# A change to a kernel

A Trainium2 kernel in raw Bass. Each change is traced through the code before it is run; then its result is given, and at the end why.

## The inputs

From the reference program:

~~~python
D_MODEL = 1024
BATCH = 1
SEQ = 256
DEPTH = 1
HEAD_DIM = 64
DILATED_GROUPS = ((128, 1), (512, 4), (2048, 16))
N_DIL = len(DILATED_GROUPS)
HEADS_PER_GROUP = 8
N_ATTN_HEADS = N_DIL * HEADS_PER_GROUP
ATTN_WIDTH = N_ATTN_HEADS * HEAD_DIM
ATTN_OUT_WIDTH = HEADS_PER_GROUP * HEAD_DIM
ATTN_BLOCK = 128
N_REL_BUCKETS = 32
REL_MAX_DISTANCE = 2048
D_INNER = 2 * D_MODEL
SSM_HEAD_DIM = 64
N_SSM_HEADS = D_INNER // SSM_HEAD_DIM
N_SSM_GROUPS = 4
HEADS_PER_SSM_GROUP = N_SSM_HEADS // N_SSM_GROUPS
D_STATE = 128
CONV_WIDTH = 4
SSD_CHUNK = 128
XBC_WIDTH = D_INNER + 2 * N_SSM_GROUPS * D_STATE
N_BRANCHES = 2
D_FF = -(-8 * D_MODEL // (3 * 256)) * 256
IN_PROJ_WIDTH = 3 * ATTN_WIDTH + D_INNER + XBC_WIDTH + N_SSM_HEADS + N_BRANCHES * D_MODEL
EPS = 1e-6
DEPTH_2 = 4
GRID_W = 64
CTX_LEN = 256
N_MIXERS = 3
D_FF_2 = 4 * D_MODEL
GLA_HEADS = 4
GLA_KEY_DIM = D_MODEL // 2
GLA_VAL_DIM = D_MODEL
GLA_DK = GLA_KEY_DIM // GLA_HEADS
GLA_DV = GLA_VAL_DIM // GLA_HEADS
def setup_inputs(seed=0):
    out = dict(first_inputs(seed))
    for name, value in second_inputs(seed + 1).items():
        if name != "x":
            out[name + "_2"] = value
    return out
def setup_inputs(seed=0):
    import zlib
    import numpy as np
    out = dict(_drawn_inputs(seed))
    spreads = {}
    factors = {'norm1_w': 2.782,
     'conv_b': 3.427,
     'ssm_norm_w': 4.72,
     'norm2_w': 3.795,
     'g_norm_mix_2': 5.091,
     'g_norm_mlp_2': 3.401,
     'gla_b_g_2': 4.261,
     'gla_g_head_2': 8.0,
     'conv_b_pw1_2': 43.289,
     'conv_b_dw_2': 37.326,
     'conv_ln_g_2': 43.538,
     'conv_ln_b_2': 178.795,
     'conv_b_pw2_2': 64.0,
     'attn_g_q_2': 28.379,
     'attn_g_k_2': 25.991,
     'd_skip': 2.9}
    for name, (base, spread) in spreads.items():
        noise = np.random.default_rng([zlib.crc32(name.encode()), seed]).standard_normal(out[name].shape)
        drawn = base * np.exp(spread * noise) if base else spread * noise
        out[name] = __import__('jax').numpy.asarray(drawn.astype(out[name].dtype))
    for name, factor in factors.items():
        out[name] = (out[name] * factor).astype(out[name].dtype)
    return out
~~~

## The kernel

This version passes the check below. Parts that the changes do not touch are left out, as marked.

~~~python
from contextlib import ExitStack
import numpy as np
import concourse.bass as bass
from concourse import mybir
F32 = mybir.dt.float32
F32R = mybir.dt.float32r
ALU = mybir.AluOpType
ACT = mybir.ActivationFunctionType
AX = mybir.AxisListType
P = 128
D = 1024
KC = D // P
S = 256
T2 = 2 * S
# ... lines 15 to 17 left out
RAW = 4
SPL = 2
MODU = 24
GAPM = 6
HD = 64
GROUP_HEADS = 8
DILATIONS = (1, 4, 16)
NG = len(DILATIONS)
BUCKETS = 32
# ... lines 27 to 29 left out
DI = 2 * D
SSM_HEADS = DI // HD
SSM_G = 4
NST = 128
XBC = DI + 2 * SSM_G * NST
FF = 2816
FC = FF // P
XC = XBC // P
LAYERS = 4
FF2 = 4 * D
GH = 4
DV = 256
GCH = 64
# ... lines 43 to 48 left out
    at, n = {}, 0
    for name, w in items:
        at[name] = (n, w)
        n += w
    return at, n
VEC, NVEC = layout([
# ... lines 55 to 59 left out
CST, NCST = layout([("ident", P), ("ones", P), ("tri", P), ("blocks", P), ("causal", GCH), ("anticausal", GCH),
# ... lines 61 to 88 left out
    rel = np.zeros((BUCKETS, 384 + NG * 384), np.float32)
# ... lines 90 to 107 left out
class Role:
    def __init__(self, eng, sems):
        self.eng, self.sems, self.n = eng, sems, {}
    def value(self, key):
        return self.n.get(key, 0)
    def next(self, name, k=1, key=None):
        key = key or "w " + name
        self.n[key] = self.n.get(key, 0) + k
        return self.sems[name], self.value(key)
    def made(self, name, k=1):
        self.n["m " + name] = self.n.get("m " + name, 0) + k
        return self.sems[name], k
    def answered(self, made, taken):
        return self.sems[taken], self.value("m " + made)
    def own(self, name):
        return self.sems[name], self.value("m " + name)
SEMS = (["raw_loaded%d" % i for i in range(RAW)] + [
    "first_loaded", "params_loaded", "tables_loaded", "x_loaded", "ctx_loaded", "first_summed", "rel_table", "rel_stored", "rel_loaded0", "rel_loaded1", "wg2_loaded",
    "rope_loaded", "result_ready", "stored",
# ... lines 127 to 133 stand in the diff
    "spread_ready", "gap_ready", "decay_ready", "spread_exp", "mix_ready", "y_ready", "y_taken",
    "zg_ready", "z_ready", "zlog_ready", "cum_ready", "expb_ready", "gaps_ready", "kd_exp", "kd_ready",
# ... lines 136 to 139 left out
def unit_plan():
    u = []
    def run(what, n):
        u.extend((what, k) for k in range(n))
# ... lines 144 to 153 stand in the diff
    for p, n in enumerate((8, 8, 6)):
        run(("ffn_in", p), n)
# ... lines 156 to 174 left out
    ring = []
# ... lines 176 to 190 left out
def mod_beside(what, k):
# ... lines 192 to 195 left out
    if isinstance(what, tuple) and isinstance(what[0], tuple) and what[0][1] < LAYERS - 1 and what[1] < 2:
        (kind, layer), p = what
        n = 8 * p + (4 if kind == "mlp_out" else 0) + k
# ... lines 199 to 204 stand in the diff
    split = [p for p, (what, k) in enumerate(ring) if not is_mod(what)]
    plain = [p for p, (what, k) in enumerate(ring) if is_mod(what)]
    at = {}
# ... lines 208 to 214 left out
def place(nc, ctx):
    b = Buffers()
    def sb(stack, name, shape, dt=F32):
        return stack.enter_context(nc.sbuf_tensor(name, shape, dt))
    b.vec = sb(ctx, "vec", [P, NVEC])
    b.cst = sb(ctx, "cst", [P, NCST])
    b.raw = [sb(ctx, f"raw{i}", [P, KC, UC]) for i in range(RAW)]
    b.whi = [sb(ctx, f"whi{i}", [P, KC, UC], F32R) for i in range(SPL)]
    b.wlo = [sb(ctx, f"wlo{i}", [P, KC, UC], F32R) for i in range(SPL)]
    b.x = sb(ctx, "x", [P, KC, T2])
    b.part = [sb(ctx, f"part{i}", [P, T2]) for i in range(4)]
    b.rstd = sb(ctx, "rstd", [P, T2])
    b.cond = sb(ctx, "cond", [P, KC, 32])
    b.modrow = sb(ctx, "modrow", [P, UC])
    b.mod = [sb(ctx, f"mod{i}", [P, 2 * MODC]) for i in range(2)]
    b.modg = [sb(ctx, f"modg{i}", [P, 2 * KC * 2]) for i in range(2)]
    b.sg = [sb(ctx, f"sg{i}", [P, T2]) for i in range(2)]
# ... lines 232 to 251 stand in the diff
            b.xdt = sb(st, "xdt", [P, 2, DI])
            b.dt = sb(st, "dt", [P, 8, 2, SSM_HEADS])
# ... lines 254 to 259 left out
            b.big = [sb(st, f"big{n}", [P, DI // P, S], F32R) for n in ("hi", "lo")]
            b.ssm_out = sb(st, "ssm_branch_out", [P, KC, S])
    b.xn = [sb(ctx, f"xn{n}", [P, KC, T2], F32R) for n in ("hi", "lo")]
    with ExitStack() as st:
        b.hid = [sb(st, f"hid{n}", [P, KC, T2], F32R) for n in ("hi", "lo")]
# ... lines 265 to 271 left out
        two = lambda name, shape: [[sb(st, f"{name}{i}{j}", shape) for j in range(2)] for i in range(2)]
# ... lines 273 to 282 left out
    with ExitStack() as st:
# ... lines 284 to 287 left out
        b.pt = [[sb(st, f"pt{i}{j}", [P, 4, P]) for j in range(2)] for i in range(2)]
# ... lines 289 to 294 stand in the diff
    return b.gqk[:, GH + h, :].rearrange("p (a t) -> p a t", t=P) if d else b.kdt0[h % 2][:]
# ... lines 296 to 300 left out
PAIR_STEPS = [(j, qt) for j in range(QH // 2) for qt in (0, 2, 1, 3)]
SCORE_BANKS, TURNED_BANKS, VALUE_BANKS = ((0, 1), (6, 7)), (4, 5), (2, 3)
def loads(nc, b, dram, R, sp):
# ... lines 304 to 306 left out
    sp.dma_start(b.cst[:, o:o + w], dram["cst"][:, o:o + w]).then_inc(R.sems["first_loaded"], 16)
    sp.dma_start(b.vec[:, 0:KC], dram["vec"][:, 0:KC]).then_inc(R.sems["first_loaded"], 16)
    wall, ring = dram["wall"], dram["ring"]
    split, plain, at = places(ring)
    for pos in range(len(ring)):
        if pos >= RAW:
            before = pos - RAW
            if is_mod(ring[before][0]):
                sp.wait_ge(R.sems["mod_rows"], plain.index(before) + 1)
            else:
                sp.wait_ge(R.sems["lo_ready"], split.index(before) + 1)
        sp.dma_start(b.raw[pos % RAW][:].rearrange("p k n -> p (k n)"), wall[pos]) \
            .then_inc(R.sems[f"raw_loaded{pos % RAW}"], 16)
        if pos == 1:
            sp.dma_start(b.vec[:, KC:NVEC], dram["vec"][:, KC:NVEC]).then_inc(R.sems["params_loaded"], 16)
            sp.dma_start(b.cst[:, 0:o], dram["cst"][:, 0:o]).then_inc(R.sems["params_loaded"], 16)
            sp.dma_start(b.cst[:, o + w:NCST], dram["cst"][:, o + w:NCST]).then_inc(R.sems["params_loaded"], 16)
# ... lines 324 to 329 stand in the diff
    sp.wait_ge(R.sems["stored"], 16)
def products(nc, b, R, pe, ring):
    mm = nc.tensor.matmul
    g = {"chunks": 0, "unit": 0, "norms": 0, "mods": 0}
    split, plain, at = places(ring)
    bank = b.bank
    cst = lambda name: b.cst[:, CST[name][0]:CST[name][0] + CST[name][1]]
    ident, ones, tri = cst("ident"), cst("ones"), cst("tri")
    def three(out, w, x, first, last):
        (wh, wl), (xh, xl) = w, x
        mm(out, wh, xh, start=first, stop=False)
        mm(out, wh, xl, start=False, stop=False)
        return mm(out, wl, xh, start=False, stop=last)
    def unit(x, t, kc=KC, k0=0, tokens_out=False, fresh=False, single=False,
# ... lines 344 to 346 left out
        for c in range(1 if single else 2):
# ... lines 348 to 357 left out
            else:
                tiles = t // P // 2
# ... lines 360 to 374 left out
            pe.wait_ge(R.sems["chunk_taken"], g["chunks"] - 1)
# ... lines 376 to 384 left out
    def mods(layer, n, bank_of_sums, first):
        for _ in range(n):
            m = g["mods"]
            pos = plain[m]
# ... lines 389 to 401 left out
    def mod_sums(m, layer, bank_of_sums, first):
        pe.wait_ge(R.sems["mod_rows_taken"], m + 1)
        for c in range(2):
            o = UC + 4 * (m - MODU * layer - first) + 2 * c
            last = mm(bank_of_sums[:, o:o + 2], b.modrow[:, c * P:(c + 1) * P], cst("strips"), start=True, stop=True)
        last.then_inc(*R.made("mod_ready"))
    def stage(n, x, t, fresh=False, beside=None, between=None, **kw):
        for k in range(n):
            what, number = ring[split[g["unit"]]]
            unit(x, t, fresh=fresh and k == 0, between=between and (lambda: between(k)), **kw)
            if beside:
# ... lines 413 to 421 stand in the diff
        g["norms"] += 1
# ... lines 423 to 425 left out
        mm(bank[4][:, 0:t], ones, b.part[(n - 1) % 2][:, 0:t], start=False, stop=True).then_inc(*R.made("sum_ready"))
# ... lines 427 to 432 left out
    stage(6, b.xn1, S, fresh=True)
# ... lines 434 to 436 left out
    for gr in range(NG):
        last = mm(bank[(4, 6, 7)[gr]][0:GROUP_HEADS, 0:384], b.relb[:, gr * GROUP_HEADS:(gr + 1) * GROUP_HEADS],
                  b.rel[:, 0:384], start=True, stop=True)
# ... lines 440 to 501 stand in the diff
        mm(bank[6][:, ct * 64:ct * 64 + 32], tri, b.dt[:, 2, ct, :], start=True, stop=True)
# ... lines 503 to 509 stand in the diff
    for gr in range(SSM_G):
# ... lines 511 to 513 left out
    pe.wait_ge(*R.next("state_taken", SSM_G))
    spread = [5, 6]
    def spread_sums(n):
        ct, quad = n // 8, n % 8
# ... lines 518 to 526 left out
    for ct in range(2):
# ... lines 528 to 535 stand in the diff
            n = ct * 8 + quad
            if quad < 7:
                spread_sums(n + 1)
            pe.wait_ge(*R.next("mix_ready"))
            if n >= 2:
                pe.wait_ge(*R.next("y_taken"))
            for h in range(4):
# ... lines 543 to 546 left out
                if ct:
                    last = mm(out, b.state1[:, head // 8, (head % 8) * HD:(head % 8 + 1) * HD],
# ... lines 549 to 555 stand in the diff
    stage(4, b.big, S, k0=KC, fresh=True)
    stage(8, b.xn1, S)
    stage(4, b.big, S, fresh=True)
    norm_sum(S)
    for p, n in enumerate((8, 8, 6)):
        stage(n, b.xn1, S, fresh=(p == 0))
        stage(4, b.big, S, kc=n, fresh=True)
# ... lines 563 to 587 left out
        def turn(h, c, tiles, out):
            for tt in tiles:
                last = nc.tensor.transpose(out[:, tt * P:(tt + 1) * P], b.go[:, tt, c * P:(c + 1) * P], ident)
            last.then_inc(*R.made("ot_ready"))
# ... lines 592 to 598 left out
        stage(1, b.xn, T2, fresh=True, single=True)
        pe.wait_ge(R.sems["chunk_taken"], 2 * at[("gla_qk", i // 3)])
        stage(4, b.xn, T2, beside=first_gates)
        stage(4, b.xn, T2, tokens_out=True, beside=first_weights)
        for _ in slow_unit(b.xn, t):
            pass
        pe.wait_ge(R.sems["chunk_taken"], 2 * at[("gla_r", i // 3)])
# ... lines 606 to 663 left out
        pe.wait_ge(R.sems["chunk_taken"], 2 * at[("gla_out", i // 3)])
        stage(4, b.xn, t, fresh=True)
    def conv():
        def depthwise(k):
            pe.wait_ge(R.sems["chunk_taken"], 2 * (at["pw1"] + k + 1))
# ... lines 669 to 689 left out
        stage(8, b.xn, T2, fresh=True, between=join_before, beside=depthwise_before)
# ... lines 691 to 697 left out
        stage(4, b.xn, T2, fresh=True)
# ... lines 699 to 730 left out
        def turn(n):
            tiles = 4 if PAIR_STEPS[n][1] < 2 else 2
            for odd in range(2):
                pe.wait_ge(*R.next("diag_ready"))
                if n:
                    pe.wait_ge(*R.next("turned_taken"))
                for i in range(tiles):
                    last = mm(bank[TURNED_BANKS[odd]][:, i * P:(i + 1) * P],
                              b.prob[n % 2][odd][:, i * P:(i + 1) * P], b.diag[n % 2][odd][:], start=True, stop=True)
                last.then_inc(*R.made("turned_ready"))
        def values(n):
            j, qt = PAIR_STEPS[n]
            tiles = range(4) if qt < 2 else range(2, 4)
            pe.wait_ge(R.sems["turned_taken"], turned_before + 2 * (n + 1))
            if n % 4 == 0 and j >= 2:
                pe.wait_ge(R.sems["part_lo"], parts_before + j - 1)
            for i, kt in enumerate(tiles):
                for odd in range(2):
                    base = HD * odd
                    last = mm(bank[VALUE_BANKS[j % 2]][base:base + HD, qt * P:(qt + 1) * P],
                              b.av[:, kt, (j // 2) * HD:(j // 2 + 1) * HD], b.pt[n % 2][odd][:, i, :],
                              start=(i == 0), stop=(i == len(tiles) - 1))
            last.then_inc(*R.made("values_ready"))
        stage(2, b.xn, T2, fresh=True, beside=heads_before)
        stage(1, b.xn, T2, tokens_out=True, beside=lambda k: heads_before(2))
        stage(4, b.xn, T2, beside=lambda k: heads_before(3 + k))
        pe.wait_ge(R.sems["chunk_taken"], 2 * at["att_out"])
# ... lines 758 to 775 left out
        stage(4, b.xn, T2, fresh=True)
# ... lines 777 to 797 left out
def splits_and_functions(nc, b, R, act, ring):
    fn = nc.scalar.activation
    g = {"unit": 0, "taken": 0, "part": 0}
    blocks, plain, at = places(ring)
    bank = b.bank
    def tables():
        nc.scalar.preload_act_table_set("natural_log_exp_and_others")
    def split():
        u = g["unit"]
        pos = blocks[u]
        act.wait_ge(R.sems[f"raw_loaded{pos % RAW}"], 16 * (pos // RAW + 1))
        if u >= SPL:
            act.wait_ge(*R.next("chunk_ready", 2, "hl_free"))
        nc.scalar.copy(b.whi[u % SPL][:], b.raw[pos % RAW][:]).then_inc(*R.made("hi_ready"))
        g["unit"] += 1
    def part(dst, src=None, width=None, by_chunk=None):
        if by_chunk is None:
            act.wait_ge(*R.next("part_ready"))
        else:
            act.wait_ge(R.sems["chunk_taken"], by_chunk)
        src = b.part[g["part"] % 4][:, 0:width] if src is None else src
        nc.scalar.copy(dst, src).then_inc(*R.made("part_hi"))
        g["part"] += 1
    def chunk():
        act.wait_ge(*R.next("chunk_ready", 1, "evac"))
    def room():
        act.wait_ge(R.sems["chunk_taken"], R.value("evac") + (-2))
    def stage(n, body=None, last=False):
        for k in range(n):
            if not (last and k == n - 1):
                split()
            if body is None:
                R.n["evac"] = R.n.get("evac", 0) + 2
            else:
                body(k)
            g["taken"] += 1
    def bank_of(c):
        return bank[2 * (g["taken"] % SPL) + c]
# ... lines 836 to 839 left out
    def squares(src, t, n=KC):
        act.wait_ge(*R.next("norm_input"))
        act.wait_ge(R.sems["part_lo"], R.value("m part_hi"))
        for c in range(n):
            square(c, src(c), t)
# ... lines 845 to 848 left out
                act.wait_ge(R.sems["chunk_taken"], R.value("evac"))
                square(2 * k + c, b.x[:, 2 * k + c, 0:t], t)
        return body
    def rstd(t, width):
# ... lines 853 to 865 left out
    act.wait_ge(R.sems["dve_step"], 1)
    act.wait_ge(R.sems["x_loaded"], 16)
    for c in range(KC):
        if c >= 4:
            act.wait_ge(*R.next("first_summed"))
        fn(b.part[c % 4][:, 0:S], b.x[:, c, 0:S], ACT.Square).then_inc(*R.made("square_ready"))
    rstd_of(S, D)
    split()
    for c in range(KC):
        part(b.xn1[0][:, c, :], width=S)
    act.wait_ge(R.sems["params_loaded"], 48)
# ... lines 877 to 898 stand in the diff
            n, w, bias = 2 * (k % 2) + c, VEC["conv_w"][0] + 4 * (2 * k + c) + 3, VEC["conv_b"][0] + 2 * k + c
            chunk()
# ... lines 901 to 918 left out
    fn(ab, ab, ACT.Exp, scale=-1.0).then_inc(*R.made("act_step"))
    act.wait_ge(*R.own("act_step"))
    fn(ab, ab, ACT.Ln, bias=1.0).then_inc(*R.made("dt_log"))
    act.wait_ge(*R.next("toend_in"))
    fn(b.dt[:, 6, 0, :], b.dt[:, 6, 0, :], ACT.Exp).then_inc(*R.made("toend_exp"))
    for n in range(16):
        act.wait_ge(*R.next("gap_ready"))
        fn(b.gap[n % 2][:], b.gap[n % 2][:], ACT.Exp).then_inc(*R.made("decay_ready"))
        if n >= 8:
            fn(b.part[n % 2][:], bank[5 + n % 2][:], ACT.Exp).then_inc(*R.made("spread_exp"))
    def gates(k):
        for c in range(2):
# ... lines 931 to 939 stand in the diff
    stage(8)
# ... lines 941 to 960 left out
    def operand_parts(i, which, t):
        for c in range(KC):
            act.wait_ge(*R.next("part_ready"))
            p = b.part[g["part"] % 4]
            for s in range(t // S):
                o, sc, sh = s * S, 2 * (which * KC + c) + s, 2 * (3 * which * KC + c) + s
                fn(p[:, o:o + S], p[:, o:o + S], ACT.Identity, scale=b.modg[i % 2][:, sc:sc + 1],
                   bias=b.mod[i % 2][:, sh:sh + 1]).then_inc(*R.made("act_step"))
# ... lines 969 to 1109 left out
                act.wait_ge(R.sems["chunk_taken"], R.value("evac"))
# ... lines 1111 to 1113 left out
        def exponent(n):
            nk = T2 if PAIR_STEPS[n][1] < 2 else S
            act.wait_ge(*R.next("neg_max"))
            for odd in range(2):
                col = 2 * (n % 2) + odd
                fn(b.prob[n % 2][odd][:, 0:nk], bank[SCORE_BANKS[n % 2][odd]][:, 0:nk], ACT.Exp,
                   bias=b.small[:, 20 + col:21 + col], scale=HD ** -0.5,
                   accum_out=b.small[:, 24 + col:25 + col]).then_inc(*R.made("exp_ready"))
# ... lines 1122 to 1167 left out
def halves_and_mixes(nc, b, R, pool, ring, dram):
    tt = nc.gpsimd.tensor_tensor
    g = {"part": 0}
    split, plain, at = places(ring)
    def part(hi, lo, src=None, width=None):
        pool.wait_ge(*R.next("part_hi"))
        src = b.part[g["part"] % 4][:, 0:width] if src is None else src
        tt(lo, src, hi, ALU.subtract).then_inc(*R.made("part_lo"))
        g["part"] += 1
# ... lines 1177 to 1188 left out
    def parts(n, pair, t):
# ... lines 1190 to 1192 left out
    parts(KC, b.xn1, S)
    pool.wait_ge(R.sems["rel_table"], 1)
# ... lines 1195 to 1209 stand in the diff
        last = tt(b.gap[n % 2][:], b.gap[n % 2][:], b.cbm[:, gr:gr + 1, :].to_broadcast([P, 4, P]), ALU.mult)
        if ct:
# ... lines 1212 to 1218 stand in the diff
        for c in range(4 * gr, 4 * gr + 4):
            part(b.big[0][:, c, 0:S], b.big[1][:, c, 0:S], width=S)
# ... lines 1221 to 1231 left out
            pool.wait_ge(R.sems["chunk_taken"], 2 * at[("gla_g1", i // 3)])
# ... lines 1233 to 1251 left out
            pool.wait_ge(R.sems["chunk_taken"], 2 * at["att_k"] + 2)
# ... lines 1253 to 1258 left out
def vectors(nc, b, R, dve, ring):
    ttn, sct, stt, cp = nc.vector.tensor_tensor, nc.vector.tensor_scalar, nc.vector.scalar_tensor_tensor, \
        nc.vector.tensor_copy
    g = {"unit": 0, "taken": 0, "part": 0, "rows": 0}
    blocks, plain, at = places(ring)
    bank = b.bank
    def vec(name, c=0, w=1):
        o = VEC[name][0]
        if isinstance(c, int):
            return b.vec[:, o + c:o + c + w]
        return b.vec[:, bass.ds(c + o, w)]
    def cst(name):
        return b.cst[:, CST[name][0]:CST[name][0] + CST[name][1]]
    def at_chunk(buf, c):
        if isinstance(c, int):
            return buf[:, c, :]
        return buf[:, bass.ds(c, 1), :].rearrange("p a t -> p (a t)")
    def step(ins):
        ins.then_inc(*R.made("dve_step"))
        dve.wait_ge(*R.own("dve_step"))
    def split():
        u = g["unit"]
        dve.wait_ge(*R.next("hi_ready"))
        ttn(b.wlo[u % SPL][:], b.raw[blocks[u] % RAW][:], b.whi[u % SPL][:], ALU.subtract).then_inc(*R.made("lo_ready"))
        g["unit"] += 1
    def part(width):
        if g["part"] >= 4:
            dve.wait_ge(*R.next("part_lo"))
        g["part"] += 1
        return b.part[(g["part"] - 1) % 4][:, 0:width]
# ... lines 1289 to 1291 left out
    def chunk():
        dve.wait_ge(*R.next("chunk_ready"))
    def bank_of(c):
        return bank[2 * (g["taken"] % SPL) + c]
    def stage(n, body, last=False):
        for k in range(n):
            if not (last and k == n - 1):
                split()
            what, number = ring[blocks[g["taken"]]]
            body(k)
            g["taken"] += 1
# ... lines 1303 to 1311 stand in the diff
        if m:
            dve.wait_ge(R.sems["mod_ready"], m)
        cp(b.modrow[:], bank_of_rows[:, 0:UC]).then_inc(*R.made("mod_rows_taken"))
        g["rows"] += 1
    def take_mods(layer, k, n, sums):
        dve.wait_ge(R.sems["mod_ready"], MODU * layer + k + n)
        m = b.mod[layer % 2][:].rearrange("p (m s) -> p m s", s=2)
        ttn(m[:, 2 * k:2 * (k + n), :], sums[:, UC + 4 * k:UC + 4 * (k + n)].rearrange("p (m s) -> p m s", s=2),
            vec("b_mod", layer * MODC + 2 * k, 2 * n).unsqueeze(2).to_broadcast([P, 2 * n, 2]), ALU.add) \
            .then_inc(*R.made("mod_taken"))
        if k + n == MODU:
            dve.wait_ge(*R.own("mod_taken"))
            for which, name in enumerate(("g_mix", "g_mlp")):
                sc = m[:, (1 + 3 * which) * KC:(2 + 3 * which) * KC, :]
                stt(b.modg[layer % 2][:].rearrange("p (n c s) -> p n c s", n=2, s=2)[:, which, :, :], sc, 1.0,
                    vec(name, layer * KC, KC).unsqueeze(2).to_broadcast([P, KC, 2]), ALU.add, ALU.mult) \
                    .then_inc(*R.made("dve_step"))
            dve.wait_ge(*R.own("dve_step"))
# ... lines 1330 to 1366 left out
    stage(6, take_to(b.qk, S, reverse=True))
    dve.wait_ge(*R.next("rel_rows"))
    for gr in range(NG):
        last = ttn(b.reltab[:, gr, :], bank[(4, 6, 7)[gr]][0:GROUP_HEADS, 0:384],
                   b.rel[0:GROUP_HEADS, 384 * (gr + 1):384 * (gr + 2)], ALU.add)
    last.then_inc(*R.made("rel_table"))
    stage(6, take_to(b.qk, S, off=12))
    def take_v(k):
        for c in range(2):
            chunk()
            dst = b.v[:, c, k * UC:(k + 1) * UC] if isinstance(k, int) else b.v[:, c, bass.ds(k * UC, UC)]
# ... lines 1378 to 1425 stand in the diff
    def conv4(k):
        for tap in range(3):
            for c in range(2):
                n, ch = 2 * (k % 2) + c, 2 * k + c
# ... lines 1430 to 1432 left out
                elif tap == 1:
                    dve.wait_ge(R.sems["chunk_taken"], R.value("m chunk_taken") + (c - 1))
                else:
                    dve.wait_ge(R.sems["dve_step"], R.value("m dve_step") + (c - 1))
                ins = stt(b.cacc[n][:], b.cin[n][:, tap:tap + S], vec("conv_w", ch * 4 + tap), b.cacc[n][:],
                          ALU.mult, ALU.add)
                ins.then_inc(*R.made(("chunk_taken", "dve_step", "conv_ready")[tap]))
        if k:
            conv_out(k - 1)
# ... lines 1442 to 1449 stand in the diff
        for c in range(2):
# ... lines 1451 to 1454 left out
    dve.wait_ge(*R.own("chunk_taken"))
    lin, ab = b.dt[:, 0, :, :], b.dt[:, 1, :, :]
    stt(ab, lin, -1.0, lin, ALU.mult, ALU.max).then_inc(*R.made("dt_abs"))
    dve.wait_ge(*R.next("dt_log"))
    step(stt(b.dt[:, 3, :, :], lin, 0.0, ab, ALU.max, ALU.add))
    for ct in range(2):
        last = stt(b.dt[:, 2, ct, :], b.dt[:, 3, ct, :], -1.0, b.dt[:, 7, 0, :], ALU.mult, ALU.mult)
    last.then_inc(*R.made("dta_ready"))
    for ct in range(2):
        for gr in range(SSM_G):
# ... lines 1465 to 1471 left out
        last = cp(b.dt[:, 4 + s, :, :], bank[6][:, 0:128].rearrange("p (c s h) -> p s c h", c=2, s=2)[:, s, :, :])
# ... lines 1473 to 1478 left out
    for gr in range(SSM_G):
# ... lines 1480 to 1489 left out
    def gap(n):
        ct, quad = n // 8, n % 8
# ... lines 1492 to 1499 left out
    for n in range(16):
        if n < 15 and n != 7:
            gap(n + 1)
        ct, quad = n // 8, n % 8
# ... lines 1504 to 1530 stand in the diff
            chunk()
            o = b.ssm_out[:, 2 * (k % 4) + c, :]
            if k < 4:
                cp(o, bank_of(c)[:, 0:S]).then_inc(*R.made("chunk_taken"))
            else:
                ttn(o, bank_of(c)[:, 0:S], o, ALU.add).then_inc(*R.made("chunk_taken"))
    stage(8, take_ssm)
    dve.wait_ge(*R.own("chunk_taken"))
    def take_gates(k):
        for c in range(2):
            R.n["w chunk_ready"] += 1
            dve.wait_ge(*R.next("gate_ready"))
            ch = 2 * (k % 4) + c
# ... lines 1544 to 1578 left out
        for _ in range(2 if ahead else 0):
# ... lines 1580 to 1853 left out
        def pair(j):
            dve.wait_ge(*R.next("values_ready", 4))
            cp(part(T2), bank[VALUE_BANKS[j % 2]][:]).then_inc(*R.made("part_ready"))
# ... lines 1857 to 1897 left out
    ring = unit_plan()
    reltab = nc.dram_tensor("relative_offsets", [GROUP_HEADS, NG, 384], F32, kind="Internal").ap()
# ... lines 1900 to 1903 left out
        sems = {n: ctx.enter_context(nc.semaphore(n)) for n in SEMS}
# ... lines 1905 to 1940 left out
    vec = np.concatenate([cols[n] for n in VEC], axis=1)
# ... lines 1942 to 1952 left out
    ffn_in, ffn_out = a["w_ffn_in"][0], a["w_ffn_out"][0]
# ... lines 1954 to 2023 left out
    relb = np.ascontiguousarray(a["rel_bias"])
    tokens = np.concatenate([a["x"][0], a["ctx_2"][0]])
    x = np.ascontiguousarray(tokens.T.reshape(KC, P, T2).transpose(1, 0, 2))
    cst, rel, rope = constants()
# ... lines 2028 to 2040 left out
~~~

## The check

Each version is built for the chip and then run in the instruction-level simulator with its race detector on. The run must end, and the outputs must be finite and agree with the reference within bounds. A version can fail by a data race, a semaphore race, a deadlock, NaN or inf, wrong values, a read of memory that it has not written, or a refusal by the build. The simulator fills memory that was never written with NaN and refuses most reads of bytes that still belong to an earlier tile.

## Change 1, to the kernel above

~~~diff
--- before.py
+++ after.py
@@ -127,7 +127,7 @@
     "cond_ready", "mod_ready", "mod_taken", "mod_rows", "mod_rows_taken", "hi_ready", "lo_ready", "chunk_ready", "chunk_taken", "part_ready", "part_hi", "part_lo",
     "dve_step", "act_step", "norm_input", "square_ready", "square_summed", "sum_ready", "stat_read", "rstd_ready",
     "gate_ready", "rel_rows", "cin_ready", "conv_ready", "xbc_ready",
-    "scores_ready", "logits_taken", "neg_max", "exp_ready", "recip_ready", "probs_ready", "turned_ready",
+    "scores_ready", "piece_ready", "fill_taken", "z_sig", "z_gated", "logits_taken", "neg_max", "exp_ready", "recip_ready", "probs_ready", "turned_ready",
     "turned_taken", "values_ready",
     "dt_abs", "dt_log", "dta_ready", "sums_ready", "xs_turned", "xs_taken", "b_turned", "b_taken",
     "toend_in", "toend_exp", "toend_ready", "state_ready", "state_taken", "cb_ready", "cb_taken",
@@ -144,10 +144,10 @@
     run("q", 6)
     run("k", 6)
     run("v", 6)
+    run("z", 8)
     run("attn_branch", 4)
     run("xbc", 12)
     run("dt", 1)
-    run("z", 8)
     run("ssm", 8)
     run("gates", 8)
     run("out", 4)
@@ -199,6 +199,10 @@
         if n < MODU - 2 * GAPM:
             return layer + 1, 2 * GAPM + n
     return None
+def mod_first(layer, m):
+    return 2 * GAPM if layer else 18 if m >= 18 else 0
+def mod_last(layer, m):
+    return m == MODU - 1 or (layer == 0 and m == 17)
 def is_mod(what):
     return isinstance(what, tuple) and what[0] == "mod"
 def places(ring):
@@ -232,20 +236,22 @@
     b.small = sb(ctx, "small", [P, 64])
     with ExitStack() as one:
         b.xn1 = [sb(one, f"xn1{n}", [P, KC, S], F32R) for n in ("hi", "lo")]
-        b.attn_out = sb(one, "attn_branch_out", [P, KC, S])
+        b.z = sb(one, "z", [P, DI // P, S])
         with ExitStack() as st:
-            b.ao = [sb(st, f"ao{n}", [P, 4, S], F32R) for n in ("hi", "lo")]
             b.qk = sb(st, "qk", [P, 2 * AW // P, S])
             b.v = sb(st, "v", [P, 2, AW])
-            b.rel = sb(st, "rel", [BUCKETS, 384 * (1 + NG)])
-            b.relb = sb(st, "relb", [BUCKETS, NG * GROUP_HEADS])
-            b.reltab = sb(st, "reltab", [GROUP_HEADS, NG, 384])
-            b.bias = [sb(st, f"bias{i}", [P, NG, S]) for i in range(2)]
-            b.logits = [sb(st, f"logits{i}", [P, NG, S]) for i in range(2)]
-            b.turned = [sb(st, f"turned{i}", [P, 6, P]) for i in range(2)]
-        b.y = sb(one, "y", [P, DI // P, S])
+            b.ao = [sb(st, f"ao{n}", [P, 4, S], F32R) for n in ("hi", "lo")]
+            b.bias = [sb(st, "bias", [P, 2 * NG, S])[:], b.x[:, 0:2 * NG, S:T2]]
+            with ExitStack() as tables:
+                b.rel = sb(tables, "rel", [BUCKETS, 384 * (1 + NG)])
+                b.relb = sb(tables, "relb", [BUCKETS, NG * GROUP_HEADS])
+                b.reltab = sb(tables, "reltab", [GROUP_HEADS, NG, 384])
+            b.logits = [sb(st, f"logits{i}", [P, 2, NG, S]) for i in range(2)]
+            b.turned = sb(st, "turned", [P, 4 * NG, P])
+        b.attn_out = sb(one, "attn_branch_out", [P, KC, S])
+        b.xs = sb(one, "xs", [P, DI // P, S])
         with ExitStack() as st:
-            b.xbc = sb(st, "xbc", [P, XC, S])
+            b.bc = sb(st, "bc", [P, 2 * SSM_G, S])
             with ExitStack() as cv:
                 b.cin = [sb(cv, f"cin{i}", [P, S + 4]) for i in range(4)]
                 b.cacc = [sb(cv, f"cacc{i}", [P, S]) for i in range(4)]
@@ -289,6 +295,16 @@
         b.diag = [[sb(st, f"diag{i}{j}", [P, P]) for j in range(2)] for i in range(2)]
     b.bank = [ctx.enter_context(nc.psum_tensor(f"bank{i}", [P, 512], F32)) for i in range(8)]
     return b
+PAIRS = [(j, qt) for j in range(GROUP_HEADS // 2) for qt in range(2)]
+PIECES = ((0, 2, 7, 0), (1, 0, 6, 0), (0, 0, 4, 0), (1, 1, 6, S), (0, 1, 4, S), (1, 2, 7, S))
+def turned_groups(qt):
+    tiles = [(odd, gr, kt) for odd in range(2) for gr in range(NG) for kt in range(qt + 1)]
+    return [tiles[n:n + 4] for n in range(0, len(tiles), 4)]
+def diagonal_of(b, n, odd):
+    o = P * (2 * (n % 2) + odd)
+    return b.sg[0][:, o:o + P]
+def xbc_column(b, c):
+    return b.xs[:, c, :] if c < DI // P else b.bc[:, c - DI // P, :]
 def gated_queries(b, h, d):
     return b.gqk[:, h, :] if d else b.qb0[h % 2][:]
 def turned_keys(b, h, d):
@@ -324,6 +340,8 @@
         if pos == RAW - 1:
             sp.dma_start(b.rel[:], dram["rel"]).then_inc(R.sems["tables_loaded"], 16)
             sp.dma_start(b.relb[:], dram["relb"]).then_inc(R.sems["tables_loaded"], 16)
+        if ring[pos] == (("ffn_in", 0), 0):
+            sp.wait_ge(R.sems["logits_taken"], len(PAIRS))
             sp.dma_start(b.x[:, :, S:T2], dram["x"][:, :, S:T2]).then_inc(R.sems["ctx_loaded"], 16)
     sp.wait_ge(*R.next("result_ready"))
     sp.dma_start(dram["out"], b.x[:, :, 0:S]).then_inc(R.sems["stored"], 16)
@@ -413,9 +431,9 @@
                 beside(k)
             mod = mod_beside(what, number)
             if mod:
-                mods(mod[0], 1, bank[5], 2 * GAPM if mod[0] else 0)
-                if mod[1] == MODU - 1:
-                    mod_sums(MODU * (mod[0] + 1) - 1, mod[0], bank[5], 0)
+                mods(mod[0], 1, bank[5], mod_first(*mod))
+                if mod_last(*mod):
+                    mod_sums(MODU * mod[0] + mod[1], mod[0], bank[5], 0)
     def norm_sum(t, n=KC):
         if g["norms"]:
             pe.wait_ge(*R.next("stat_read"))
@@ -440,62 +458,95 @@
     last.then_inc(*R.made("rel_rows"))
     stage(6, b.xn1, S)
     stage(6, b.xn1, S, tokens_out=True)
-    pe.wait_ge(R.sems["chunk_taken"], 2 * at["attn_branch"])
-    steps = [(h, qt) for h in range(GROUP_HEADS) for qt in range(2)]
+    pe.wait_ge(R.sems["chunk_taken"], 2 * at["z"])
+    pe.wait_ge(R.sems["mod_taken"], 1)
+    def beside():
+        for k in range(8):
+            s = g["unit"] % SPL
+            pe.wait_ge(*R.next("lo_ready"))
+            for c in range(2):
+                if k:
+                    pe.wait_ge(R.sems["fill_taken"], 2 * k + c - 1)
+                for r in range(KC):
+                    last = three(bank[2 + c][:, 0:S], [w[s][:, r, c * P:(c + 1) * P] for w in (b.whi, b.wlo)],
+                                 [h[:, r, 0:S] for h in b.xn1], r == 0, r == KC - 1)
+                    if r == KC - 1:
+                        last.then_inc(*R.made("chunk_ready"))
+                        g["chunks"] += 1
+                        R.next("chunk_taken")
+                    if r % 2:
+                        yield
+            g["unit"] += 1
+    def go_on(parts, n):
+        for _ in range(n):
+            next(parts, None)
     def scores(n):
-        h, qt = steps[n]
+        j, qt = PAIRS[n]
         nk = P * (qt + 1)
-        base = HD * (h % 2)
-        if n >= 2:
+        if n:
             pe.wait_ge(*R.next("logits_taken"))
-        for gr in range(NG):
-            c = gr * 4 + h // 2
-            out = bank[4][:, gr * P:(gr + 1) * P] if qt == 0 else \
-                bank[6 + gr // 2][:, (gr % 2) * S:(gr % 2) * S + nk]
-            last = mm(out, b.qk[base:base + HD, c, qt * P:(qt + 1) * P],
+        for odd, gr, o, col in PIECES:
+            c, base = gr * 4 + j, HD * odd
+            if (odd, gr) == (1, 2):
+                pe.wait_ge(*R.own("piece_ready"))
+            last = mm(bank[o][:, col:col + nk], b.qk[base:base + HD, c, qt * P:(qt + 1) * P],
                       b.qk[base:base + HD, 12 + c, 0:nk], start=True, stop=True)
-        last.then_inc(*R.made("scores_ready"))
-    before = R.n["w part_lo"]
+            if (odd, gr) in ((0, 1), (1, 2)):
+                last.then_inc(*R.made("scores_ready"))
+            elif (odd, gr) == (0, 2):
+                last.then_inc(*R.made("piece_ready"))
     def values(n):
-        h, qt = steps[n]
-        kt = qt + 1
-        if n >= 8 and n % 4 == 0:
-            pe.wait_ge(R.sems["part_lo"], before + h // 2 - 1)
-        base = HD * (h % 2)
-        for i in range(NG * kt):
-            col = (i // kt) * GROUP_HEADS * HD + h * HD
-            last = mm(bank[2 + (h // 2) % 2][base:base + HD, qt * P:(qt + 1) * P],
-                      b.v[:, i % kt, col:col + HD], b.turned[n % 2][:, i, :], start=(i == 0),
-                      stop=(i == NG * kt - 1))
-        last.then_inc(*R.made("values_ready"))
+        j, qt = PAIRS[n]
+        pe.wait_ge(R.sems["turned_taken"], sum(len(turned_groups(q)) for _, q in PAIRS[:n + 1]))
+        if qt == 0 and j:
+            pe.wait_ge(R.sems["part_ready"], KC + j)
+        tiles = [(gr, kt) for gr in range(NG) for kt in range(qt + 1)]
+        for i, (gr, kt) in enumerate(tiles):
+            for odd in range(2):
+                base, col = HD * odd, (gr * GROUP_HEADS + 2 * j + odd) * HD
+                last = mm(bank[5][base:base + HD, qt * P:(qt + 1) * P], b.v[:, kt, col:col + HD],
+                          b.turned[:, odd * len(tiles) + i, :], start=(i == 0), stop=(i == len(tiles) - 1))
+                if i == len(tiles) - 1:
+                    last.then_inc(*R.made("values_ready"))
+    def turn(n):
+        j, qt = PAIRS[n]
+        for group in turned_groups(qt):
+            m = R.value("m turned_ready")
+            if m >= 2:
+                pe.wait_ge(R.sems["turned_taken"], m - 1)
+            for i, (odd, gr, kt) in enumerate(group):
+                pe.wait_ge(R.sems["diag_ready"], 2 * n + odd + 1)
+                last = mm(bank[m % 2][:, i * P:(i + 1) * P], b.logits[n % 2][:, odd, gr, kt * P:(kt + 1) * P],
+                          diagonal_of(b, n, odd), start=True, stop=True)
+            last.then_inc(*R.made("turned_ready"))
+    parts = beside()
     scores(0)
-    for n, (h, qt) in enumerate(steps):
-        if n + 1 < len(steps):
+    go_on(parts, 2)
+    for n in range(len(PAIRS)):
+        if n + 1 < len(PAIRS):
             scores(n + 1)
-        kt = qt + 1
-        pe.wait_ge(*R.next("probs_ready"))
-        if n:
-            pe.wait_ge(*R.next("turned_taken"))
-        for i in range(NG * kt):
-            last = nc.tensor.transpose(bank[i // 4][:, (i % 4) * P:(i % 4 + 1) * P],
-                                       b.logits[n % 2][:, i // kt, (i % kt) * P:(i % kt + 1) * P], ident)
-        last.then_inc(*R.made("turned_ready"))
+        go_on(parts, 3)
         if n:
             values(n - 1)
-    pe.wait_ge(*R.next("turned_taken"))
-    values(len(steps) - 1)
+        go_on(parts, 2)
+        turn(n)
+        go_on(parts, 3)
+    assert next(parts, None) is None
+    values(len(PAIRS) - 1)
+    R.next("turned_taken", R.value("m turned_ready"))
+    R.next("diag_ready", 2 * len(PAIRS))
     stage(4, b.ao, S, kc=4, fresh=True)
     stage(12, b.xn1, S)
     stage(1, b.xn1, S, tokens_out=True)
     for ct in range(2):
         for gr in range(SSM_G):
             if gr == 0 and ct == 0:
-                pe.wait_ge(R.sems["chunk_taken"], 2 * at["z"])
+                pe.wait_ge(R.sems["chunk_taken"], 2 * at["ssm"])
             if ct * SSM_G + gr >= 2:
                 pe.wait_ge(*R.next("xs_taken"))
             for c in range(4):
                 last = nc.tensor.transpose(bank[4 + gr % 2][:, c * P:(c + 1) * P],
-                                           b.xbc[:, gr * 4 + c, ct * P:(ct + 1) * P], ident)
+                                           b.xs[:, gr * 4 + c, ct * P:(ct + 1) * P], ident)
             last.then_inc(*R.made("xs_turned"))
     pe.wait_ge(*R.next("dta_ready"))
     for ct in range(2):
@@ -503,7 +554,7 @@
         last = mm(bank[6][:, ct * 64 + 32:ct * 64 + 64], ones, b.dt[:, 2, ct, :], start=True, stop=True)
     last.then_inc(*R.made("sums_ready"))
     for gr in range(SSM_G):
-        last = nc.tensor.transpose(bank[7][:, gr * P:(gr + 1) * P], b.xbc[:, 16 + gr, 0:P], ident)
+        last = nc.tensor.transpose(bank[7][:, gr * P:(gr + 1) * P], b.bc[:, gr, 0:P], ident)
     last.then_inc(*R.made("b_turned"))
     pe.wait_ge(*R.next("xs_taken", 2))
     pe.wait_ge(*R.next("b_taken"))
@@ -528,8 +579,8 @@
         if ct:
             pe.wait_ge(*R.next("cb_taken"))
         for gr in range(SSM_G):
-            last = mm(bank[4][:, gr * P:(gr + 1) * P], b.xbc[:, 16 + gr, ct * P:(ct + 1) * P],
-                      b.xbc[:, 20 + gr, ct * P:(ct + 1) * P], start=True, stop=True)
+            last = mm(bank[4][:, gr * P:(gr + 1) * P], b.bc[:, gr, ct * P:(ct + 1) * P],
+                      b.bc[:, SSM_G + gr, ct * P:(ct + 1) * P], start=True, stop=True)
         last.then_inc(*R.made("cb_ready"))
         spread_sums(ct * 8)
         for quad in range(8):
@@ -549,7 +600,6 @@
                               b.part[2 + n % 2][:, h * P:(h + 1) * P], start=False, stop=True)
             last.then_inc(*R.made("y_ready"))
     pe.wait_ge(*R.next("y_taken", 2))
-    stage(8, b.xn1, S)
     for gr in range(SSM_G):
         norm_sum(S, n=4)
     stage(4, b.big, S, fresh=True)
@@ -877,22 +927,38 @@
     cv = VEC["c"][0]
     fn(b.small[:, 0:16], b.vec[:, cv:cv + 16], ACT.Sigmoid).then_inc(*R.made("gate_ready"))
     stage(18)
-    def exponent(n):
+    def z_column(c):
+        chunk()
+        nc.scalar.copy(b.z[:, 2 * (g["taken"] - at["z"]) + c, :], bank[2 + c][:, 0:S]).then_inc(*R.made("fill_taken"))
+    tables()
+    for n, (j, qt) in enumerate(PAIRS):
+        nk = P * (qt + 1)
         act.wait_ge(*R.next("neg_max"))
-        nk = P * (n % 2 + 1)
-        fn(b.logits[n % 2][:, :, 0:nk], b.logits[n % 2][:, :, 0:nk], ACT.Exp, bias=b.small[:, 20 + n % 2:21 + n % 2],
-           accum_out=b.small[:, 24 + n % 2:25 + n % 2]).then_inc(*R.made("exp_ready"))
-    for n in range(2 * GROUP_HEADS):
-        exponent(n)
+        for odd in range(2):
+            col = 2 * (n % 2) + odd
+            L = b.logits[n % 2][:, odd, :, 0:nk]
+            fn(L, L, ACT.Exp, bias=b.small[:, 20 + col:21 + col], accum_out=b.small[:, 24 + col:25 + col]) \
+                .then_inc(*R.made("exp_ready"))
+        z_column(0)
         act.wait_ge(*R.next("recip_ready"))
-        nk = P * (n % 2 + 1)
-        fn(b.logits[n % 2][:, :, 0:nk], b.logits[n % 2][:, :, 0:nk], ACT.Copy,
-           scale=b.small[:, 28 + n % 2:29 + n % 2]).then_inc(*R.made("probs_ready"))
-        if n % 4 == 1 and n > 1:
-            part(b.ao[0][:, n // 4 - 1, :], width=S)
+        o = CST["ident"][0]
+        for odd in range(2):
+            col = 28 + 2 * (n % 2) + odd
+            fn(diagonal_of(b, n, odd), b.cst[:, o:o + P], ACT.Copy, scale=b.small[:, col:col + 1]) \
+                .then_inc(*R.made("diag_ready"))
+        z_column(1)
+        split()
+        g["taken"] += 1
+        if n >= 3 and n % 2:
+            part(b.ao[0][:, n // 2 - 1, :], width=S)
     part(b.ao[0][:, 3, :], width=S)
     stage(4)
     def conv_in(k):
+        if k < 8:
+            if k >= 4:
+                act.wait_ge(*R.next("z_gated"))
+            fn(b.part[k % 4][:].rearrange("p (a t) -> p a t", t=S), b.z[:, 2 * k:2 * k + 2, :], ACT.Sigmoid) \
+                .then_inc(*R.made("z_sig"))
         if k >= 2:
             act.wait_ge(*R.next("xbc_ready", 2))
         for c in range(2):
@@ -931,9 +997,8 @@
             chunk()
             room()
             fn(b.sg[c][:, 0:S], bank_of(c)[:, 0:S], ACT.Sigmoid).then_inc(*R.made("gate_ready"))
-    stage(8, gates)
     for gr in range(SSM_G):
-        squares(lambda c: b.y[:, 4 * gr + c, :], S, 4)
+        squares(lambda c: b.xs[:, 4 * gr + c, :], S, 4)
         rstd(S, DI // SSM_G)
         for c in range(4):
             part(b.big[0][:, 4 * gr + c, :], width=S)
@@ -1195,15 +1260,15 @@
     tab = dram["reltab"]
     pool.dma_start(tab, b.reltab[:]).then_inc(R.sems["rel_stored"], 16)
     pool.wait_ge(R.sems["rel_stored"], 16)
-    for h in range(GROUP_HEADS):
-        if h >= 2:
-            pool.wait_ge(R.sems["logits_taken"], 2 * (h - 1))
-        window = bass.AP(tensor=tab.tensor, offset=tab.offset + h * NG * 384, ap=[[1, P], [384, NG], [1, S]])
-        pool.dma_start(b.bias[h % 2][:], window).then_inc(R.sems[f"rel_loaded{h % 2}"], 16)
-        if h in (4, 6, 7):
-            c = {4: 0, 6: 1, 7: 2}[h]
-            part(b.ao[0][:, c, 0:S], b.ao[1][:, c, 0:S], width=S)
-    part(b.ao[0][:, 3, 0:S], b.ao[1][:, 3, 0:S], width=S)
+    for j in range(GROUP_HEADS // 2):
+        if j >= 2:
+            pool.wait_ge(R.sems["logits_taken"], 2 * (j - 1))
+        window = bass.AP(tensor=tab.tensor, offset=tab.offset + 2 * j * NG * 384, ap=[[1, P], [384, 2 * NG], [1, S]])
+        pool.dma_start(b.bias[j % 2], window).then_inc(R.sems[f"rel_loaded{j % 2}"], 16)
+        if j == 3:
+            part(b.ao[0][:, 0, 0:S], b.ao[1][:, 0, 0:S], width=S)
+    for c in range(1, 4):
+        part(b.ao[0][:, c, 0:S], b.ao[1][:, c, 0:S], width=S)
     for n in range(16):
         ct, gr = n // 8, n % 8 // 2
         pool.wait_ge(*R.next("decay_ready"))
@@ -1212,7 +1277,7 @@
             pool.wait_ge(*R.next("spread_exp"))
             last = tt(b.part[2 + n % 2][:].rearrange("p (h t) -> p h t", h=4),
                       b.part[n % 2][:].rearrange("p (h t) -> p h t", h=4),
-                      b.xbc[:, 20 + gr:21 + gr, P:2 * P].to_broadcast([P, 4, P]), ALU.mult)
+                      b.bc[:, SSM_G + gr:SSM_G + gr + 1, P:2 * P].to_broadcast([P, 4, P]), ALU.mult)
         last.then_inc(*R.made("mix_ready"))
     for gr in range(SSM_G):
         sum_squares(S, 4)
@@ -1303,9 +1368,9 @@
             beside = mod_beside(what, number)
             if beside:
                 take_rows(bank[5])
-                if beside[1] == MODU - 1:
-                    m = 2 * GAPM if beside[0] else 0
-                    take_mods(beside[0], m, MODU - m, bank[5])
+                if mod_last(*beside):
+                    m = mod_first(*beside)
+                    take_mods(beside[0], m, beside[1] + 1 - m, bank[5])
     def take_rows(bank_of_rows):
         m = g["rows"]
         dve.wait_ge(R.sems["mod_rows"], m + 1)
@@ -1378,48 +1443,55 @@
             cp(dst, bank_of(c)[:, 0:UC]).then_inc(*R.made("chunk_taken"))
     stage(6, take_v)
     def front(n):
-        h, qt = n // 2, n % 2
-        nk = P * (qt + 1)
-        L = b.logits[n % 2]
-        dve.wait_ge(*R.next("scores_ready"))
+        j, qt = PAIRS[n]
+        nk, o, col = P * (qt + 1), P - P * qt, 2 * (n % 2)
+        L, bias = b.logits[n % 2], b.bias[j % 2].rearrange("p (o g) k -> p o g k", o=2)
+        dve.wait_ge(*R.next("scores_ready", 2))
         if qt == 0:
-            dve.wait_ge(*R.next(f"rel_loaded{h % 2}", 16))
-        o = P - P * qt
-        if qt == 0:
-            stt(L[:, :, 0:nk], bank[4][:, 0:NG * P].rearrange("p (g k) -> p g k", g=NG), HD ** -0.5,
-                b.bias[h % 2][:, :, o:o + nk], ALU.mult, ALU.add).then_inc(*R.made("logits_taken"))
-        else:
-            stt(L[:, 0:2, :], bank[6][:].rearrange("p (g k) -> p g k", g=2), HD ** -0.5,
-                b.bias[h % 2][:, 0:2, o:o + nk], ALU.mult, ALU.add).then_inc(*R.made("dve_step"))
-            stt(L[:, 2, :], bank[7][:, 0:nk], HD ** -0.5, b.bias[h % 2][:, 2, o:o + nk],
-                ALU.mult, ALU.add).then_inc(*R.made("logits_taken"))
-            dve.wait_ge(*R.own("dve_step"))
+            dve.wait_ge(*R.next(f"rel_loaded{j % 2}", 16))
+        for odd in range(2):
+            stt(L[:, odd, 0:2, 0:nk], bank[4 + 2 * odd][:].rearrange("p (g k) -> p g k", g=2)[:, :, 0:nk], HD ** -0.5,
+                bias[:, odd, 0:2, o:o + nk], ALU.mult, ALU.add).then_inc(*R.made("dve_step"))
+        stt(L[:, :, 2, 0:nk], bank[7][:].rearrange("p (o k) -> p o k", o=2)[:, :, 0:nk], HD ** -0.5,
+            bias[:, :, 2, o:o + nk], ALU.mult, ALU.add).then_inc(*R.made("logits_taken"))
+        dve.wait_ge(*R.own("dve_step"))
         dve.wait_ge(*R.own("logits_taken"))
-        step(nc.vector.tensor_reduce(b.small[:, 16 + n % 2:17 + n % 2], L[:, :, 0:nk], AX.XY, ALU.max))
-        sct(b.small[:, 20 + n % 2:21 + n % 2], b.small[:, 16 + n % 2:17 + n % 2], -1.0, None, ALU.mult) \
+        for odd in range(2):
+            nc.vector.tensor_reduce(b.small[:, 16 + col + odd:17 + col + odd], L[:, odd, :, 0:nk], AX.XY, ALU.max) \
+                .then_inc(*R.made("dve_step"))
+        dve.wait_ge(*R.own("dve_step"))
+        sct(b.small[:, 20 + col:22 + col], b.small[:, 16 + col:18 + col], -1.0, None, ALU.mult) \
             .then_inc(*R.made("neg_max"))
     def pair(c):
-        dve.wait_ge(*R.next("values_ready", 4))
+        dve.wait_ge(R.sems["values_ready"], 4 * (c + 1))
         cp(part(S).rearrange("p (a t) -> p a t", t=P),
-           bank[2 + c % 2][:, 0:S].rearrange("p (a t) -> p a t", t=P)[:, :, ::-1]).then_inc(*R.made("part_ready"))
+           bank[5][:, 0:S].rearrange("p (a t) -> p a t", t=P)[:, :, ::-1]).then_inc(*R.made("part_ready"))
     front(0)
-    for n in range(16):
-        kt = n % 2 + 1
-        dve.wait_ge(*R.next("exp_ready"))
-        nc.vector.reciprocal(b.small[:, 28 + n % 2:29 + n % 2], b.small[:, 24 + n % 2:25 + n % 2]) \
+    for n, (j, qt) in enumerate(PAIRS):
+        col = 2 * (n % 2)
+        dve.wait_ge(*R.next("exp_ready", 2))
+        nc.vector.reciprocal(b.small[:, 28 + col:30 + col], b.small[:, 24 + col:26 + col]) \
             .then_inc(*R.made("recip_ready"))
-        if n < 15:
+        if n + 1 < len(PAIRS):
             front(n + 1)
-        dve.wait_ge(*R.next("turned_ready"))
-        n0 = min(4, NG * kt)
-        turned = b.turned[n % 2]
-        last = cp(turned[:, 0:n0, :], bank[0][:, 0:n0 * P].rearrange("p (a t) -> p a t", t=P))
-        if kt == 2:
-            last = cp(turned[:, 4:6, :], bank[1][:, 0:2 * P].rearrange("p (a t) -> p a t", t=P))
-        last.then_inc(*R.made("turned_taken"))
-        if n % 4 == 0 and n:
-            pair(n // 4 - 1)
-    pair(3)
+        if n:
+            dve.wait_ge(R.sems["values_ready"], 2 * n)
+        at_tile = 0
+        for group in turned_groups(qt):
+            m = R.value("w turned_ready")
+            dve.wait_ge(*R.next("turned_ready"))
+            cp(b.turned[:, at_tile:at_tile + len(group), :],
+               bank[m % 2][:, 0:len(group) * P].rearrange("p (a t) -> p a t", t=P)).then_inc(*R.made("turned_taken"))
+            at_tile += len(group)
+        if n >= 2 and qt == 0:
+            pair(j - 1)
+        split()
+        g["taken"] += 1
+    pair(GROUP_HEADS // 2 - 1)
+    R.next("values_ready", 2 * len(PAIRS))
+    R.n["w chunk_ready"] += 16
+    dve.wait_ge(R.sems["fill_taken"], 16)
+    cp(b.small[:, 62:63], b.small[:, 63:64]).then_inc(*R.made("chunk_taken", 16))
     stage(4, take_to(b.attn_out, S))
     for c in range(4):
         step(nc.vector.memset(b.cin[c][:, 0:3], 0.0))
@@ -1442,8 +1514,12 @@
     def conv_out(k):
         for c in range(2):
             dve.wait_ge(*R.next("gate_ready"))
-            ttn(at_chunk(b.xbc, k * 2 + c), b.cacc[2 * (k % 2) + c][:], b.sg[c][:, (k % 2) * S:(k % 2 + 1) * S],
+            ttn(xbc_column(b, k * 2 + c), b.cacc[2 * (k % 2) + c][:], b.sg[c][:, (k % 2) * S:(k % 2 + 1) * S],
                 ALU.mult).then_inc(*R.made("xbc_ready"))
+        if k < 8:
+            dve.wait_ge(*R.next("z_sig"))
+            z = b.z[:, 2 * k:2 * k + 2, :]
+            ttn(z, z, b.part[k % 4][:].rearrange("p (a t) -> p a t", t=S), ALU.mult).then_inc(*R.made("z_gated"))
     stage(12, conv4)
     conv_out(11)
     def take_dt(k):
@@ -1504,27 +1580,22 @@
         dve.wait_ge(*R.next("y_ready"))
         for c in range(2):
             ch = quad * 2 + c
-            last = stt(b.y[:, ch, ct * P:(ct + 1) * P], b.xbc[:, ch, ct * P:(ct + 1) * P], vec("dskip", ch),
-                       bank[n % 2][:, c * P:(c + 1) * P], ALU.mult, ALU.add)
+            y = b.xs[:, ch, ct * P:(ct + 1) * P]
+            last = stt(y, y, vec("dskip", ch), bank[n % 2][:, c * P:(c + 1) * P], ALU.mult, ALU.add)
         last.then_inc(*R.made("y_taken"))
+        dve.wait_ge(*R.own("y_taken"))
+        y = b.xs[:, 2 * quad:2 * quad + 2, ct * P:(ct + 1) * P]
+        ttn(y, y, b.z[:, 2 * quad:2 * quad + 2, ct * P:(ct + 1) * P], ALU.mult).then_inc(*R.made("dve_step"))
         if n == 7:
             cb()
             gap(8)
-    dve.wait_ge(*R.own("y_taken"))
-    def take_z(k):
-        for c in range(2):
-            chunk()
-            dve.wait_ge(*R.next("gate_ready"))
-            y = at_chunk(b.y, k * 2 + c)
-            step(ttn(y, y, b.sg[c][:, 0:S], ALU.mult))
-            ttn(y, bank_of(c)[:, 0:S], y, ALU.mult).then_inc(*R.made("chunk_taken"))
-    stage(8, take_z)
+    dve.wait_ge(*R.own("dve_step"))
     for gr in range(SSM_G):
         x_ready()
         dve.wait_ge(*R.next("rstd_ready"))
         for c in range(4):
             ch = 4 * gr + c
-            stt(part(S), b.y[:, ch, :], vec("ssm_norm", ch), b.rstd[:, 0:S], ALU.mult, ALU.mult) \
+            stt(part(S), b.xs[:, ch, :], vec("ssm_norm", ch), b.rstd[:, 0:S], ALU.mult, ALU.mult) \
                 .then_inc(*R.made("part_ready"))
     def take_ssm(k):
         for c in range(2):
~~~

### Trace

1. The hunks, in order.
 - SEMS gains `piece_ready`, `fill_taken`, `z_sig`, `z_gated`.
 - The `z` units move ahead of `attn_branch`.
 - `mod_first`/`mod_last` split layer 0's modulation at m=17/18 (bank 5).
 - SBUF: `z`, `xs`, `bc` replace `y`, `xbc`; `bias[1]` is `b.x[:, 0:6, S:T2]`; the tables share bytes with `logits`; `attn_out` and `xs` share with `qk`.
 - Loads: the context DMA waits on `logits_taken`.
 - PE: pairs of heads, z matmuls between (banks 2, 3), values in bank 5, turns in 0, 1.
 - ACT: z copies, diagonals in `sg[0]`, sigmoids of z in `part`.
 - Pool: bias windows per pair. DVE: `front`, `pair`, the dummy `cp`, gating of z and y.

2. Ring and counts. q, k, v make 18 units, so z is 18..25, `attn_branch` 26..29, xbc 30..41, dt 42, ssm 43. ACT has split unit 18 on leaving `stage(18)`; the loop splits 19..26, and the next `stage(4)` begins at 27. DVE's loop does the same. ACT's "evac" goes 36, 52 after z, 60 after the stage: this matches unit 30.

3. Does the generator come out even? It yields on odd r: 4 per chunk, 8 per unit, 64 in all. Calls are 2 + 8·8 = 66, so call 65 ends it and the assert holds.

4. Can the loop deadlock? On entering trip n, 8n+2 yields are done. After three more, z chunk 0 (yield 8n+4) is out before `turn(n)`, so ACT's `z_column(0)` cannot block the diagonals. `turn(n)` needs `diag_ready` 2n+2, which needs `recip_ready`, which needs `exp_ready`: none needs chunk 1. Chunk 1 comes at 8n+8, after the turn. Only call 8n+9 waits for `lo_ready` of the next unit, by which time DVE has its turned groups and ACT its chunk 1. Trip 0: unit 19 needs `lo_ready` 20, made at the end of DVE's trip 0. Trip 4: DVE's `pair(1)` wants `values_ready` 8, and values(3) was issued before turn(4). Trip 7: values(7) follows the loop and `pair(3)` waits for 16. No cycle appears.

5. Bank reuse. z: `fill_taken` 2k+c-1 names exactly chunk (k-1, c). Turns: group m waits for `turned_taken` m-1; groups are 2 for qt=0 and 3 for qt=1, 20 in all, and both sides advance by 20. Bank 5: values(2j) waits for `part_ready` KC+j, and `pair(j-1)` is the (8+j)th part. DVE's trip 2j makes it after turn(2j), before values(2j) in PE trip 2j+1.

6. Row tiles. Scores contract over 64 rows at base 0 or 64. The Trainium skill's PSUM page says different row tiles may not access one bank at the same time. Bank 4 gets odd=0 only and bank 6 odd=1 only; bank 7 gets both, and `pe.wait_ge(*R.own("piece_ready"))` stands before (1, 2). Between steps, scores(n) waits for `logits_taken` n. The two `values` halves are column tiles on partitions 0-63 and 64-127 of bank 5, whose has_written bits lie in different quadrants, so interleaved starts are safe.

7. Modulation and bank 5. Sums are written at UC+4m (the printed call passes first=0) and read at UC+4k: 0..17, then 18..23. `pe.wait_ge(R.sems["mod_taken"], 1)` holds values back until DVE has read the first 18. `mod_taken` now rises twice in layer 0; the body of `mods` is left out. Rows 18 on follow a unit on `b.ao`, hence follow `pair(3)`.

8. `front`: bank 4+2·odd holds groups 0, 1 at columns 0, 256; bank 7 holds group 2 by odd. This agrees with PIECES. The window's 6 rows are (odd, group) from head 2j, as the rearrange reads them. Each stt has one PSUM input. Max, negative and sum columns are 16..31, alternating by n%2 without overlap.

9. Overlaid bytes. Tables take 6144+96+4608 bytes; logits take 2·6144, so `logits0` covers `rel` and `logits1` covers `reltab`. Does the DMA of `reltab` finish first? `front(0)` waits for `rel_loaded0`, whose DMA Pool issues after `rel_stored` 16. That also follows `rel_table`, and so PE's reads. `bias[1]` in x: the context load waits for `logits_taken` 8, so it cannot land early. Pool refills slot j%2 after 2(j-1), the last reader of j-2. `attn_out` lands on `qk` after all scores. `cacc` may meet `ao`, but it is written from xbc chunks, which PE finishes after the `ao` units.

10. Logits and diagonals. Front(n) runs in DVE trip n-1, after trip n-2 took every turned group of n-2, so logits[n%2] and the `sg` slots are free. `turned` is overwritten after `values_ready` 2n, the end of values(n-1).

11. z sigmoid into `part[k%4]`: is Pool still subtracting from `part`? ACT's split of unit 28 in the preceding `stage(4)` waits for chunks of unit 26, which uses `ao` lo; the printed `fresh=True` should carry those `part_lo` waits, though the body of `unit` is left out. From k=4 ACT waits for `z_gated` k-3, so part[0] is free at k=4. `conv_out(k)` waits for `z_sig` of the same k. `z_gated` 5..8 are never waited on, but `dve.wait_ge(*R.own("chunk_taken"))` after dt follows them on the in-order queue before z is read again.

12. y in place: PE's transposes of `xs` precede DVE's `xs_turned` reads, and later readers use `xdt` and `bc`. `y_taken` is waited for before the product with z, and `dve_step` before the norm. The removed gates took 16 `gate_ready` increments and their 16 waits together.

13. The dummy `cp(b.small[:, 62:63], b.small[:, 63:64])` reads column 63. Who writes it? No printed line does. ACT opens with `act.wait_ge(R.sems["dve_step"], 1)`, so DVE makes an early step for ACT that is left out, perhaps a constant in `small`. The printed code does not settle it. The +16 comes after `fill_taken` 16 and brings `chunk_taken` to 52, where unit 26 expects it.

14. Space: the attention stage grows from about 96.7 to 100 KiB, while the SSM stage trades `y`+`xbc` for `z`+`xs`+`bc` at the same 40 KiB. The total cannot be formed.

15. Weighing: every traced wait closes, and no certain fault was met. What remains is unseen: column 63 (an unwritten read), counts on `mod_taken`, and space. The riskiest new access is the bias window in `b.x`, closed by `sp.wait_ge(R.sems["logits_taken"], len(PAIRS))`. The forecast is a pass.

Verdict before the run: it passes the check (chance of passing: 75 in 100).

### Result

The version passed the check. It also gave the right result on a Trainium2 chip.

## Why change 1 passed

A near version failed with a data race:

~~~text
PsumBankConflict: PSUM bank conflict (core 0): PE WRITE(bank7) and the earlier PE WRITE(bank7) both use PSUM bank 7, partitions 0-31, and nothing orders them: the earlier instruction is PE instruction #1056 and engine PE is only synchronized with PE instructions through #1055. PSUM collision: two Tensor Engine matmuls from different row tiles (stationary operands at SBUF partitions 0 and 64, tiling mode 64x128) write the same PSUM bank quadrant (partitions 0-127 and 0-127) without ordering. The PE array runs different row tiles of one tiling mode concurrently; on trn2 this is NRT error 1004 (PSUM_COLLISION) at 4 or more fp32 columns per matmul and silently wrong sums at 1-2 columns.
[cut]
~~~

From that version to this one:

~~~diff
--- before.py
+++ after.py
@@ -128,5 +128,5 @@
     "dve_step", "act_step", "norm_input", "square_ready", "square_summed", "sum_ready", "stat_read", "rstd_ready",
     "gate_ready", "rel_rows", "cin_ready", "conv_ready", "xbc_ready",
-    "scores_ready", "fill_taken", "z_sig", "z_gated", "logits_taken", "neg_max", "exp_ready", "recip_ready", "probs_ready", "turned_ready",
+    "scores_ready", "piece_ready", "fill_taken", "z_sig", "z_gated", "logits_taken", "neg_max", "exp_ready", "recip_ready", "probs_ready", "turned_ready",
     "turned_taken", "values_ready",
     "dt_abs", "dt_log", "dta_ready", "sums_ready", "xs_turned", "xs_taken", "b_turned", "b_taken",
@@ -488,8 +488,12 @@
         for odd, gr, o, col in PIECES:
             c, base = gr * 4 + j, HD * odd
+            if (odd, gr) == (1, 2):
+                pe.wait_ge(*R.own("piece_ready"))
             last = mm(bank[o][:, col:col + nk], b.qk[base:base + HD, c, qt * P:(qt + 1) * P],
                       b.qk[base:base + HD, 12 + c, 0:nk], start=True, stop=True)
             if (odd, gr) in ((0, 1), (1, 2)):
                 last.then_inc(*R.made("scores_ready"))
+            elif (odd, gr) == (0, 2):
+                last.then_inc(*R.made("piece_ready"))
     def values(n):
         j, qt = PAIRS[n]
@@ -518,5 +522,5 @@
     parts = beside()
     scores(0)
-    go_on(parts, 6)
+    go_on(parts, 2)
     for n in range(len(PAIRS)):
         if n + 1 < len(PAIRS):
@@ -527,6 +531,6 @@
         go_on(parts, 2)
         turn(n)
-        go_on(parts, 2)
-    go_on(parts, 8 * KC)
+        go_on(parts, 3)
+    assert next(parts, None) is None
     values(len(PAIRS) - 1)
     R.next("turned_taken", R.value("m turned_ready"))
~~~

The place where the near version broke was PSUM bank 7. `PIECES` sends both heads' third group there: `(0, 2, 7, 0)` first and `(1, 2, 7, S)` last. With `base = HD * odd`, their operands start at partitions 0 and 64, so they are different row tiles. Their columns differ, but the bank and quadrants are the same. Banks 4 and 6 each receive only one parity.

The passing version increments `piece_ready` on the `(0, 2)` matmul and runs `pe.wait_ge(*R.own("piece_ready"))` before `(1, 2)`. The increment sits on the matmul itself, so it fires on completion. The near version has neither line. Its message reports two PE writes to bank 7 from stationary operands at partitions 0 and 64, the earlier one #1056, with PE synchronized only through #1055. It does not name the matmuls, but the order across steps is held in both versions, as the next sentence says, so they are that pair. The other bank 7 order, `(1, 2)` of one step and `(0, 2)` of the next, is held by `pe.wait_ge(*R.next("logits_taken"))`, which stands in both versions.

The rule is in the message and on the Trainium skill's PSUM page: different row tiles of one tiling mode may not write one bank quadrant at once, and software must order them. The changed `go_on` counts play no part in that message.

The trace in hindsight. The forecast was right. Step 6 decided it: it found that bank 7 alone takes both row tiles and quoted the `piece_ready` wait.

Step 8 is false in "Max, negative and sum columns are 16..31": those three use 16..27, and 28..31 hold the reciprocals. Step 14's "about 96.7" KiB recounts to 98912 bytes, about 96.6; its 100 KiB holds.

Step 15 named the bias window in `b.x` as riskiest, while the near run failed at bank 7. Steps 7, 11 and 13 leaned on left-out lines (`mods` and `mod_beside`, the body of `unit`, column 63 of `small`). The pass settles the open doubts in the build and the simulator: the `mod_taken` counts, the unwritten read and the space.

To carry over. When attention scores for two heads are computed in one step from operands at partitions 0 and 64, list which row tile writes each PSUM bank quadrant, and where one bank quadrant receives both, look for a wait that covers the earlier matmul's completion, or an explicit drain.
